# A change to a kernel

A Trainium2 kernel in raw Bass. Each change is traced through the code before it is run; then its result is given, and at the end why.

## The inputs

From the reference program:

~~~python
D_MODEL = 1024
BATCH = 1
SEQ = 256
DEPTH = 1
MIX_WIDTH = D_MODEL
ATT_HEADS = 8
ATT_HEAD_DIM = 64
ATT_W = ATT_HEADS * ATT_HEAD_DIM
ROPE_DIM = ATT_HEAD_DIM // 4
ROPE_THETA = 500000.0
MOBA_BLOCK = 256
MOBA_TOPK = 3
Q_BLOCK = 64
MLSTM_HEADS = 4
MLSTM_QK_DIM = 64
MLSTM_V_DIM = 128
ML_QK_W = MLSTM_HEADS * MLSTM_QK_DIM
ML_V_W = MLSTM_HEADS * MLSTM_V_DIM
MLSTM_CHUNK = 64
D_FF = 4 * D_MODEL
EPS = 1e-6
IN_SPLITS = (ATT_W, ATT_W, ATT_W, ML_QK_W, ML_QK_W, ML_V_W, ML_V_W, MLSTM_HEADS, MLSTM_HEADS)
IN_WIDTH = 3 * ATT_W + 2 * ML_QK_W + 2 * ML_V_W + 2 * MLSTM_HEADS
DEPTH_2 = 2
ATTN_HEADS = 4
HEAD_DIM = 64
ATTN_W = ATTN_HEADS * 2 * HEAD_DIM
ROT_DIM = HEAD_DIM // 4
Q_BLOCK_2 = 128
CONV_W = 512
CONV_K = 31
D_FF_2 = ((int(math.ceil(8 * D_MODEL / 3)) + 255) // 256) * 256
N_BRANCH = 2
Q_OFF = 0
K_OFF = Q_OFF + ATTN_W
V_OFF = K_OFF + ATTN_W
C_OFF = V_OFF + ATTN_W
G_OFF = C_OFF + 2 * CONV_W
N_IN = G_OFF + N_BRANCH * D_MODEL
N_MOD = 6
def setup_inputs(seed=0):
    out = dict(first_inputs(seed))
    for name, value in second_inputs(seed + 1).items():
        if name != "x":
            out[name + "_2"] = value
    return out
def setup_inputs(seed=0):
    import zlib
    import numpy as np
    out = dict(_drawn_inputs(seed))
    spreads = {}
    factors = {'b_igate': 28.357,
     'g_mlstm_out': 3.505,
     'g_mix_post': 3.405,
     'g_mlp_pre': 4.018,
     'g_mlp_post': 4.231,
     'ada_b_2': 3.423,
     'norm1_g_2': 8.0,
     'lambda_q1_2': 6.925,
     'lambda_k1_2': 5.012,
     'subln_g_2': 38.71,
     'dw_conv_b_2': 25.402,
     'conv_ln_g_2': 45.947,
     'conv_ln_b_2': 43.769,
     'norm2_g_2': 8.0,
     'final_g_2': 32.152,
     'lambda_q2_2': 2.698}
    for name, (base, spread) in spreads.items():
        noise = np.random.default_rng([zlib.crc32(name.encode()), seed]).standard_normal(out[name].shape)
        drawn = base * np.exp(spread * noise) if base else spread * noise
        out[name] = __import__('jax').numpy.asarray(drawn.astype(out[name].dtype))
    for name, factor in factors.items():
        out[name] = (out[name] * factor).astype(out[name].dtype)
    return out
~~~

## The kernel

This version passes the check below. Parts that the changes do not touch are left out, as marked.

~~~python
from contextlib import ExitStack
import numpy as np
import concourse.bass as bass
from concourse import mybir
F32 = mybir.dt.float32
F32R = mybir.dt.float32r
I32 = mybir.dt.int32
ALU = mybir.AluOpType
ACT = mybir.ActivationFunctionType
AX = mybir.AxisListType
P = 128
S = 256
TT = S // P
D = 1024
KD = D // P
GF = 512
GT = GF // P
CK = 4
RING = 3
LEAD = 2
# ... lines 21 to 32 left out
TAPS = 31
# ... lines 34 to 36 left out
LAYERS = 2
MODS = 48
ADA_B = 8
ADA_K = P // ADA_B
ADA_T = MODS // ADA_B
ADA_W = ADA_T * P
ADA_RING = 4
ADA_P = D // ADA_K
LAMBDA_INIT = [0.8 - 0.6 * float(np.exp(-0.3 * l)) for l in range(LAYERS)]
MAGIC = 1.5 * 2.0 ** 23
# ... lines 47 to 52 stand in the diff
C_UP = C_ADD + 3 * P
C_ALL = C_UP + 3 * P
def constants():
    c = np.zeros((P, C_ALL), np.float32)
    i = np.arange(P)
    c[:, C_ID:C_ID + P] = np.eye(P)
# ... lines 59 to 67 left out
    c[:, C_ADD:C_ADD + P] = tri
    c[:, C_ADD + 2 * P:C_ADD + 3 * P] = tri
# ... lines 70 to 73 left out
class Tally:
    def __init__(self):
        self.n = {}
    def __call__(self, name, by=1):
        self.n[name] = self.n.get(name, 0) + by
        return self.n[name]
    def seen(self, name):
        return self.n.get(name, 0)
class Own:
    def __init__(self, eng, sem, steps):
        self.eng, self.sem, self.steps, self.n, self.last = eng, sem, steps, Tally(), None
# ... lines 85 to 89 left out
    def settle(self):
        self.eng.wait_ge(self.sem(self.last[0]), self.last[1])
def plan(t):
    chunks, groups = [], {}
    def group(name, w, cols, tiles, start=0):
        _, ids = groups.setdefault(name, (len(groups), []))
        for k in range(start, tiles, CK):
            nk = min(CK, tiles - k)
            rows = w[k * P:(k + nk) * P, :]
            parts, at = [], 0
            for lo, n in cols:
                parts.append((at, n, rows[:, lo:lo + n].rearrange("(k p) f -> p k f", p=P)))
                at += n
            ids.append(len(chunks))
            chunks.append((nk, parts))
# ... lines 105 to 107 left out
    for start in (0, CK):
        for n in range(2):
            group(("out", n), t["w_out"][0], [(n * GF, GF)], start + CK, start)
# ... lines 111 to 129 left out
def two_blocks(nc, t, consts, out):
# ... lines 131 to 139 left out
    for window, count, share in stages:
# ... lines 141 to 143 left out
    pack, srcs = {}, [
# ... lines 145 to 151 left out
    for name, ap, tiles in srcs:
        pack[name] = (NROW, ap, tiles)
        NROW += tiles
    NMOD = LAYERS * MODS
    landed, count = [], [0] * RING
# ... lines 157 to 160 left out
    for name, (_, ids) in groups.items():
# ... lines 162 to 164 left out
    with ExitStack() as ctx:
        def sb(name, shape, dt=F32, on=ctx):
            return on.enter_context(nc.sbuf_tensor(name, shape, dt))
# ... lines 168 to 170 left out
        def sem(name):
            if name not in sems:
                sems[name] = nc.alloc_semaphore(name)
            return sems[name]
        gate_rows_dram = nc.dram_tensor("gate_rows_dram", [MH, 2 * S], F32).ap()
        mm = ps("mm", [P, 4, GF])
        pa = ps("pa", [P, GF])
        pv = [ps(f"pv{i}", [P, GF]) for i in range(3)]
        cst = sb("cst", [P, C_ALL])
# ... lines 180 to 187 left out
        gain0 = sb("gain0", [P, KD])
# ... lines 189 to 197 left out
        act_hi = sb("act_hi", [P, KD, S], F32R)
        act_lo = sb("act_lo", [P, KD, S], F32R)
        hf = sb("hf", [P, 4, S])
        sq = sb("sq", [P, KD, S])
# ... lines 202 to 210 left out
        swap1 = sb("swap1", [P, KD, S], on=swapped)
# ... lines 212 to 222 left out
        rows = sb("rows", [P, P], on=start)
        adab = sb("adab", [P, P], on=start)
        c_rows = sb("c_rows", [P, ADA_K], on=start)
        c_wide = sb("c_wide", [P, P], on=start)
        cwr = sb("cwr", [P, LAYERS, GF], on=start)
        posi = sb("posi", [1, 2 * S], I32, on=start)
        posf = sb("posf", [1, 2 * S], on=start)
# ... lines 230 to 240 left out
        acol = sb("acol", [P, TT, 4], on=mixA)
# ... lines 242 to 247 left out
        v2 = sb("v2", [P, TT, GF], on=mixB)
        gates = sb("gates", [P, 16, S], on=mixB)
        cu = sb("cu", [P, GT, S + TAPS - 1], on=mixB)
# ... lines 251 to 260 left out
        outt = sb("outt", [P, TT, D], on=last)
# ... lines 262 to 265 left out
        cT = adabT[:, NMOD:NMOD + ADA_P]
        ident = cst[:, C_ID:C_ID + P]
        blocks = cst[:, C_BLK:C_BLK + ADA_B]
        ones = cst[:, C_ONE:C_ONE + P]
        def pcols(name):
            at, _, tiles = pack[name]
            return parT[:, at:at + tiles]
        def banks(name):
            g = groups[name][0]
            return mm[:, 2 * (g % 2):2 * (g % 2) + 2, :]
# ... lines 276 to 278 left out
            g = groups[name][0]
            return f"group_free{g % 2}", g // 2 + 1
        ahead_of_norm = [("out", 1), ("down", 1)] + [(l, stage, 1) for l in range(LAYERS) for stage in ("out", "down")]
        todoA = [(("in", 2), 1)] + [(("in", g), j) for g in (3, 4, 5) for j in range(2)]
        def todoB(l):
# ... lines 284 to 290 stand in the diff
        def _(sp):
            sp.dma_start(cst[:, 0:C_ADD], consts[:, 0:C_ADD]).then_inc(sem("squares_loaded"), 16)
            for half in range(2):
# ... lines 294 to 301 stand in the diff
                    l, k = j // ADA_P, j % ADA_P
                    if j >= ADA_RING:
                        sp.wait_ge(sem("ada_used"), j - ADA_RING + 1)
# ... lines 305 to 317 stand in the diff
                    continue
                for at, w, src in parts:
                    sp.dma_start(raw[:, c % RING, 0:nk, at:at + w], src).then_inc(sem(f"raw_loaded{c % RING}"), 16)
            for i in range(4):
                kh, tt = i // TT, i % TT
                sp.wait_ge(sem(f"out_ready{kh}"), tt + 1)
                f = slice(kh * GF, kh * GF + GF)
                sp.dma_start(out[0, tt * P:tt * P + P, f], outt[:, tt, f]).then_inc(sem("stored"), 16)
            sp.wait_ge(sem("stored"), 64)
        @block.tensor
        def _(pe):
            n = Tally()
            def bank(i):
                used = n.seen(f"bank{i}")
                n(f"bank{i}")
                if used:
                    pe.wait_ge(sem(f"bank{i}_free"), used)
                return pa if i == "a" else pv[i]
            def full(ins, i):
                ins.then_inc(sem(f"bank{i}_full"), 1)
                filled(i)
            def wait(name, by=1):
                pe.wait_ge(sem(name), n(name, by))
# ... lines 341 to 345 left out
            def tile_products(b0, slot, kk, k, tiles, acts, ends, which=range(3)):
                pairs = products(slot, acts)
                for f in tiles:
                    o = mm[:, b0 + f // 2, (f % 2) * S:(f % 2) * S + S]
                    fs = slice(f * P, f * P + P)
                    for i, (w, a) in enumerate(pairs):
                        if i in which:
                            ins = pe.matmul(o, w[:, kk, fs], a[:, k, :], start=(k == 0 and i == 0 and f % 2 == 0),
                                            stop=(ends and i == len(pairs) - 1), skip_group_check=True)
                return ins
            def begin(name, j):
# ... lines 357 to 360 left out
                if whole[c]:
                    pe.wait_ge(sem(f"raw_loaded{c % RING}"), landed[c])
                elif c > 0:
                    pe.wait_ge(sem("lo_done"), int(splits[c]))
            def chunk(name, j, *acts, token_major=False, ready=None, per=1):
                g, ids = groups[name]
                c = ids[j]
                nk = chunks[c][0]
                begin(name, j)
                b0 = 2 * (g % 2)
                for kk in range(nk):
                    k = CK * j + kk
                    if ready == "norm_ready":
                        if c == 0 and kk < nk - 1:
                            wait("first_lo_ready")
                        elif c == 0:
                            pe.wait_ge(sem("lo_done"), 1)
                        wait("norm_hi_ready")
                        tile_products(b0, c % RING, kk, k, range(GT), acts, False, (0, 1))
                        wait("norm_ready")
                        ins = tile_products(b0, c % RING, kk, k, range(GT), acts, j == len(ids) - 1 and kk == nk - 1, (2,))
                        continue
                    if ready and k % per == 0:
                        wait(ready)
                    ends = j == len(ids) - 1 and kk == nk - 1
                    if token_major:
                        for tt in range(TT):
                            tok = slice(tt * P, tt * P + P)
                            for i, (w, a) in enumerate(products(c % RING, acts)):
                                ins = pe.matmul(mm[:, b0 + tt, :], a[:, k, tok], w[:, kk, :], start=(k == 0 and i == 0),
                                                stop=(ends and i == 2), skip_group_check=True)
                    elif not (name in ahead_of_norm and j == len(ids) - 1):
                        ins = tile_products(b0, c % RING, kk, k, range(GT), acts, ends)
                if name in ahead_of_norm and j == len(ids) - 1:
                    for tiles, done in (((0, 1), "half_done"), ((2, 3), None)):
                        for kk in range(nk):
                            if kk == nk - 1 and done is None:
                                if name == last_product:
                                    wait("sq_added")
                                    n("sq_ready", 2)
                                    token_sums((0,))
                                else:
                                    sums_of_added()
                            ins = tile_products(b0, c % RING, kk, CK * j + kk, tiles, acts, kk == nk - 1)
                        if done:
                            ins.then_inc(sem(done), 1)
                ins.then_inc(sem("mm_done"), 1)
            def ada_sums(l, tiles):
                if tiles[0] == 0:
                    pe.wait_ge(sem("ada_used"), (l + 1) * ADA_P)
                b = bank(2) if tiles[0] == 0 else pv[2]
                for f in tiles:
                    ins = pe.matmul(b[:, f:MODS:ADA_T], ada_acc[:, l, f * P:(f + 1) * P], blocks, start=(f == 0), stop=True, skip_group_check=True)
                if tiles[-1] == ADA_T - 1:
                    full(ins, 2)
            def product(name, *acts, **kw):
                for j in range(len(groups[name][1])):
                    chunk(name, j, *acts, **kw)
            def sum_squares():
                bank("a")
                for pair in range(KD // 2):
                    wait("sq_ready")
                    for k in (2 * pair, 2 * pair + 1):
                        ins = pe.matmul(pa[:, 0:S], ones, sq[:, k, :], start=(k == 0), stop=(k == KD - 1))
                full(ins, "a")
            def token_sums(tiles):
                for k in tiles:
                    for tt in range(TT):
                        ins = pe.matmul(bank("a")[:, tt:tt + 1] if (k, tt) == (0, 0) else pa[:, tt:tt + 1], sq[:, k, tt * P:tt * P + P],
                                        ones[:, 0:1], start=(k == 0 and tt == 0), stop=(k == KD - 1), skip_group_check=True)
                return ins
            def sums_of_added():
                bank("a")
                wait("sq_added")
                pe.matmul(pa[:, 0:S], ones, sq[:, 0, :], start=True, stop=False)
                n("sq_ready", 2)
            def sum_squares_late(last=((6,), (7,)), between=None):
                for tiles in ((4, 5),) + last:
                    if between and tiles == last[0]:
                        between()
                    wait("sq_ready")
                    for k in tiles:
                        ins = pe.matmul(pa[:, 0:S], ones, sq[:, k, :], start=False, stop=(k == KD - 1))
                full(ins, "a")
            def keep_warm(count=WARM, i=1):
                if n.seen(f"bank{i}"):
# ... lines 447 to 452 stand in the diff
                if u == 4:
                    pe.wait_ge(sem("rope_done"), n.seen("rope_done"))
                q, k = qk[r, u // 2, :], qk[r, 4 + u // 2, :]
                pe.matmul(b[:, 0:P], q[:, 0:P], k[:, 0:P], start=True, stop=True)
                full(pe.matmul(b[:, P:3 * P], q[:, P:S], k, start=True, stop=True), 0)
            turned = []
            def turn(p):
                wait("probs_ready")
                b = bank(1)
                turned.append(n.seen("bank1"))
                for i in range(3):
                    ins = pe.transpose(b[:, i * P:(i + 1) * P], p[:, i * P:(i + 1) * P], ident)
                full(ins, 1)
            def apply_v(pt, v, f0, width, r0, last):
                pe.wait_ge(sem("bank1_free"), turned.pop(0))
                b = bank(2) if r0 == 0 else pv[2]
# ... lines 469 to 471 left out
                if last:
                    full(ins, 2)
            def head_squares():
                wait("hsq_ready")
                full(pe.matmul(bank("a")[:, 0:S], ones, sq[:, 0, :], start=True, stop=True), "a")
# ... lines 477 to 508 stand in the diff
            full(pe.matmul(pa[:, 0:S], ones, sq[:, 0, :], start=True, stop=True), "a")
            chunk(("in", 1), 1, act_hi, act_lo)
            chunk(("in", 2), 0, act_hi, act_lo, token_major=True)
            wait("rstd_ready")
            b = bank(0)
            for tt in range(TT):
                ins = pe.matmul(b[:, tt:tt + 1], rstd[0:1, 0, tt * P:tt * P + P], ones[0:1, 0:1], start=(tt == 0), stop=True, skip_group_check=True)
            wait("lam_ready")
            full(pe.matmul(b[:, TT:TT + LAYERS], ones[0:1, :], lams[0:1, 8:8 + LAYERS], start=False, stop=True, skip_group_check=True), 0)
            wait("hng_ready")
            pe.wait_ge(sem("gate_weights_loaded"), 64)
            b = bank(2)
# ... lines 521 to 526 left out
            def m_scores(h):
                b = bank(0)
                r = slice(QK * (h % 2), QK * (h % 2) + QK)
# ... lines 530 to 532 left out
            def m_sums(h):
                wait("mweights_ready")
                b = bank(2)
                w = pM[:, h % 2, :]
                f = slice(h * P, (h + 1) * P)
# ... lines 538 to 541 left out
                sums_at.append(filled.seen(2))
            def out_pieces(half, ks):
                name = ("out", half)
                g, ids = groups[name]
                for k in ks:
                    j, kk = divmod(k, CK)
                    if kk == 0:
# ... lines 549 to 551 left out
                    ins = tile_products(2 * (g % 2), ids[j] % RING, kk, k, range(GT), ((att_hi, att_lo), (act_hi, act_lo))[j], k == KD - 1)
                    if kk == CK - 1:
                        ins.then_inc(sem("mm_done"), 1)
            for i in range(UNITS):
                if i < len(todoA):
                    name, j = todoA[i]
                    chunk(name, j, act_hi, act_lo, token_major=name in (("in", 2), ("in", 4)))
# ... lines 559 to 571 left out
                if i == 3:
                    wait("gate_rows_ready")
                    b = bank("a")
# ... lines 575 to 686 left out
            for tiles in ((4, 5), (6,), (7,)):
                wait("sq_ready")
# ... lines 689 to 692 left out
        def _(act):
            a = Own(act, sem, "act_step")
            n = Tally()
            def wait(name, by=1):
                act.wait_ge(sem(name), n(name, by))
            def full(i):
                wait(f"bank{i}_full")
                return pa if i == "a" else pv[i]
            def split(c):
                if c >= NCH or whole[c]:
                    return
                act.wait_ge(sem(f"raw_loaded{c % RING}"), landed[c])
                if c >= RING:
                    act.wait_ge(sem("mm_done"), c - RING + 1)
                nk = chunks[c][0]
                a(act.activation(hi[:, c % RING, 0:nk, :], raw[:, c % RING, 0:nk, :], ACT.Copy), "hi_done")
            def steps(name):
                for c in groups[name][1]:
                    split(c + LEAD)
# ... lines 712 to 714 left out
            def evacuate(name, dst, func=ACT.Copy, scale=1.0):
                a(act.activation(dst, complete(name), func, scale=scale), *freed(name))
# ... lines 717 to 728 left out
            def rstd_from(width, eps, slot, n=S, i="a"):
                log_tables()
                b = full(i)
                a(act.activation(rstd[:, slot, 0:n], b[:, 0:n], ACT.Ln, scale=1.0 / width, bias=small[:, eps:eps + 1]), f"bank{i}_free")
                a.settle()
                a(act.activation(rstd[:, slot, 0:n], rstd[:, slot, 0:n], ACT.Exp, scale=-0.5), "rstd_ready")
            def squares_of_x(ready="x_ready"):
                log_tables()
                for pair in range(KD // 2):
                    wait(ready)
                    k = slice(2 * pair, 2 * pair + 2)
                    a(act.activation(sq[:, k, :], x[:, k, :], ACT.Square), "sq_ready")
            def squares_early():
                log_tables()
                for k in (slice(0, 2), slice(2, 4)):
                    wait("x_ready")
                    a(act.activation(sq[:, k, :], x[:, k, :], ACT.Square), "sq_ready")
            def squares_late(name):
                for k in (slice(4, 6), slice(6, 7), slice(7, 8)):
# ... lines 748 to 751 left out
                    a(act.activation(sq[:, k, :], x[:, k, :], ACT.Square), "sq_ready")
            def high_of_norm(src, shift=None, tiles=range(KD)):
                for k in tiles:
                    wait("hf_ready")
                    bias = shift[:, k:k + 1] if shift is not None else 0.0
                    a(act.activation(act_hi[:, k, :], src(k), ACT.Identity, bias=bias), "norm_hi_ready")
            def high(src, dst, ready, done, scale=1.0):
                wait(ready)
                a(act.activation(dst, src, ACT.Copy, scale=scale), done)
            def exps(u, s, p):
                wait("max_ready")
                i = u % 2
                for q, (lo_, hi_) in enumerate(((0, P), (P, 3 * P))):
                    a(act.activation(p[:, i, lo_:hi_], s[:, i, lo_:hi_], ACT.Exp, scale=-1.0, bias=small[:, 2 + 2 * i + q:3 + 2 * i + q],
# ... lines 766 to 799 stand in the diff
            act.sem_inc(sem("turns_ready"), 1)
            evacuate(("in", 0), qk1[:, 0:4, :])
            wait("c_loaded")
            a(act.activation(ca[:, 0, :], cT, ACT.Exp, scale=-1.0), "c_exp_ready")
            split(second_in[0] + LEAD)
# ... lines 805 to 808 left out
            split(second_in[1] + LEAD)
            for k in range(4):
                a(act.activation(hng[:, k, :], x[:, k, :], ACT.Copy, scale=gain0[:, k:k + 1]))
# ... lines 812 to 814 left out
            a.settle()
            wait("swap_cleared")
            half = QK // 8
            for dst, src in ((0, half), (half, 0)):
                act.dma_start(swap1[dst:dst + half, 4:8, :], qk1[src:src + half, 4:8, :]).then_inc(sem("keys_swapped"), 16)
            for k in range(4, KD):
                a(act.activation(hng[:, k, :], x[:, k, :], ACT.Copy, scale=gain0[:, k:k + 1]), "hng_ready" if k == KD - 1 else None)
            log_tables()
            split(groups[("in", 2)][1][0] + LEAD)
# ... lines 824 to 826 left out
            a.settle()
            a(act.activation(gate[:, 2, :], gate[:, 2, :], ACT.Exp, scale=-1.0))
            a.settle()
            a(act.activation(gate[:, 2, :], gate[:, 2, :], ACT.Ln, bias=1.0), "softplus_ready")
            exp_tables()
            def m_exps(h):
                wait("mexp_arg_ready")
                a(act.activation(sM[:, h % 2, :], sM[:, h % 2, :], ACT.Exp))
                a(act.activation(emA[:, h % 2, :], bcA[:, h, S:2 * S], ACT.Exp, scale=2.0), "mexp_done")
            def m_sums_out(h):
                b = pv[2]
                act.wait_ge(sem("bank2_full"), sums_at[h])
                a(act.activation(sq[:, 0, :], b[:, 0:S], ACT.Square), "hsq_ready")
                a(act.activation(bcA[:, h, 0:S], b[:, S:2 * S], ACT.Square), "den_ready")
                if h >= 2:
                    act.wait_ge(sem("of_ready"), MH + h - 1)
                a(act.activation(hmA[:, h % 2, :], b[:, 0:S], ACT.Copy), "bank2_free", sums_at[h])
            def m_root(h):
# ... lines 845 to 847 left out
                a(act.activation(rstd[:, i, :], emA[:, i, :], ACT.Ln, scale=1.0 / P))
                a.settle()
                a(act.activation(rstd[:, i, :], rstd[:, i, :], ACT.Exp, scale=-0.5), "rstd_ready")
            def m_high(h):
                high(hf[:, h % 2, :], act_hi[:, 4 + h, :], "of_ready", "act_hi_ready")
            def rooted_tokens(name, dst):
                src = complete(name)
                for tt in range(TT):
                    a(act.activation(dst[:, tt, :], src[:, tt, :], ACT.Copy, scale=token_root[:, tt:tt + 1]), *(freed(name) if tt == TT - 1 else ()))
            for i in range(UNITS):
                if i < len(todoA):
                    name, j = todoA[i]
                    split(groups[name][1][j] + LEAD)
                else:
# ... lines 862 to 864 left out
                    a(act.activation(mo[:, :, :], mo[:, :, :], ACT.Tanh, scale=0.5), "mo_ready")
# ... lines 866 to 944 left out
            for l in range(LAYERS):
# ... lines 946 to 961 left out
                def head_squared(h):
                    act.wait_ge(sem("bank2_full"), heads_at[l * ATTN_HEADS + h])
# ... lines 964 to 968 left out
                def heads_rstd(h, src, name):
# ... lines 970 to 973 left out
                    a(act.activation(hs[:, h, :], hs[:, h, :], ACT.Exp, scale=-0.5), "heads_ready")
                for i in range(UNITS):
# ... lines 976 to 981 left out
                    split(groups[name][1][j] + LEAD)
                    if i % 2 == 0:
                        wait("r_ready")
                        for q, (lo_, hi_) in enumerate(((0, P), (P, 3 * P))):
                            a(act.activation(pB[:, 0, lo_:hi_], pB[:, 0, lo_:hi_], ACT.Copy, scale=small[:, 14 + q:15 + q]), "first_scaled")
                    if i % 2 == 1 and i >= 3:
                        head_squared((i - 3) // 2)
                        if i == UNITS - 1:
                            heads_rstd(slice(0, 2), hs[:, 0:2, :], None)
# ... lines 991 to 997 left out
                heads_rstd(2, full("a")[:, 0:S], "banka_free")
# ... lines 999 to 1003 left out
                heads_rstd(3, full("a")[:, 0:S], "banka_free")
                wait("centred")
                a(act.activation(csq[:, :, :], cacc[:, :, :], ACT.Square), "csq_ready")
# ... lines 1007 to 1010 left out
                for half in range(2):
                    steps((l, "conv", half))
                    for pair in (2 * half, 2 * half + 1):
                        k = slice(2 * pair, 2 * pair + 2)
                        high(gates[:, k, :], act_hi[:, k, :], "mixed_ready", "mixed_hi_ready", scale=0.5)
                for c in out_chunks(l)[:-1]:
                    split(c + LEAD)
                squares_early()
                split(out_chunks(l)[-1] + LEAD)
# ... lines 1020 to 1022 left out
                split(groups[(l, "ffn", 0)][1][0] + LEAD)
                for g in range(11):
                    split(groups[(l, "ffn", g)][1][1] + LEAD)
                    a(act.activation(sq[:, 0:2, :], complete((l, "ffn", g))[:, 0, :], other(ACT.Silu)), "silu_gate_ready")
                    split(groups[(l, "ffn", g)][1][1] + 1 + LEAD)
                    high(sq[:, 4:6, :], u_hi[:, 2 * g:2 * g + 2, :], "u_f32_ready", "u_hi_ready")
                for c in groups[(l, "down", 0)][1][1:]:
                    split(c + LEAD)
                for c in groups[(l, "down", 1)][1]:
                    split(c + LEAD)
                    if c == groups[(l, "down", 1)][1][0]:
                        squares_early()
                squares_late((l, "down", 1))
            rstd_from(D, 0, 1, TT)
            a.settle()
            for tt, i in enumerate((1, "a")):
                a(act.activation(outt[:, tt, GF:], full(i)[:], ACT.Copy, scale=rstd[:, 1, tt:tt + 1]), "out_ready1")
# ... lines 1040 to 1053 stand in the diff
                    pool.dma_start(pairs[0:1, l, i // 2, i % 2, :], t[name][l:l + 1, :]).then_inc(sem("lam_loaded"), 16)
            p(pool.memset(wg[:, :, :], 0.0))
            p.settle()
            for i, (r, col, bias) in enumerate(((0, 3072, "b_igate"), (F0, 3072 + MH, "b_fgate"))):
                pool.dma_start(wg[:, :, r:r + MH], t["w_in"][0, :, col:col + MH].rearrange("(k p) f -> p k f", p=P)).then_inc(sem("gate_weights_loaded"), 16)
                pool.dma_start(gbias[:, i:i + 1], t[bias].rearrange("o h -> h o")).then_inc(sem("gate_weights_loaded"), 16)
            def swap_dims(qk, swap, name, heads=range(2)):
                pool.wait_ge(sem(freed(name)[0]), freed(name)[1])
                g, half = name[-1], QK // 8
                k = slice(4 * g, 4 * g + 4)
# ... lines 1064 to 1072 stand in the diff
                last = ("down", 1) if l == 0 else (l - 1, "down", 1)
                pool.wait_ge(sem("mm_done"), groups[last][1][-1] + 1)
                p(pool.memset(swap2[:, :, :], 0.0))
                p.settle()
                for g in (0, 1):
                    swap_dims(qk2, swap2, (l, "in", g))
        @block.vector
        def _(dve):
            v = Own(dve, sem, "dve_step")
            n = Tally()
            def wait(name, by=1):
                dve.wait_ge(sem(name), n(name, by))
            def full(i):
                wait(f"bank{i}_full")
                return pv[i]
            def link(ins, name=None, value=None):
                v(ins, name, value)
                v.settle()
            def split(c):
                if c >= NCH or whole[c]:
                    return
                dve.wait_ge(sem("hi_done"), int(splits[c]))
                nk = chunks[c][0]
                v(dve.tensor_tensor(lo[:, c % RING, 0:nk, :], raw[:, c % RING, 0:nk, :], hi[:, c % RING, 0:nk, :].bitcast(F32),
                                    ALU.subtract), "lo_done")
            def ada_columns(l):
                mc = slice(l * MODS, (l + 1) * MODS)
                link(dve.tensor_tensor(modT[:, mc], full(2)[:, 0:MODS], adabT[:, mc], ALU.add), "bank2_free")
# ... lines 1101 to 1108 left out
            def advance(c, pieces_first=False):
                if not pieces_first:
                    split(c + LEAD)
# ... lines 1112 to 1114 left out
                if pieces_first:
                    split(c + LEAD)
# ... lines 1117 to 1126 left out
            def low(src, d_hi, d_lo, hi_done, done, scale=None, shift=None):
                wait(hi_done)
                h = d_hi.bitcast(F32)
                if scale is not None:
                    ins = dve.scalar_tensor_tensor(out=d_lo, in0=src, scalar=scale, in1=h, op0=ALU.mult, op1=ALU.subtract)
                elif shift is not None:
                    ins = dve.scalar_tensor_tensor(out=d_lo, in0=src, scalar=shift, in1=h, op0=ALU.add, op1=ALU.subtract)
                else:
                    ins = dve.tensor_tensor(d_lo, src, h, ALU.subtract)
                v(ins, done)
            def normalise(gain, slot, dst, shift=None, between=None):
# ... lines 1138 to 1142 left out
                for k in range(KD):
# ... lines 1144 to 1148 left out
                    if k >= 4:
                        v.settle()
                    v(dve.scalar_tensor_tensor(out=dst(k), in0=x[:, k, :], scalar=gain[:, k:k + 1], in1=rstd[:, slot, :],
                                               op0=ALU.mult, op1=ALU.mult), "hf_ready")
                    pending.append(k)
# ... lines 1154 to 1157 left out
                v.settle()
            def conv_work(l):
                for j, k in [(j, 2 * part + a) for part in range(2) for j in range(TAPS) for a in range(2)]:
                    w = convw[:, GT * l + k, j:j + 1]
                    src = cu[:, k, j:j + S]
                    name = "conv_done" if j == TAPS - 1 else f"conv_step{k}"
                    if j == 0:
                        v(dve.tensor_scalar(cacc[:, k, :], src, w, pcols(("convb", l))[:, k:k + 1], ALU.mult, ALU.add), name)
                    else:
                        dve.wait_ge(sem(f"conv_step{k}"), v.n.seen(f"conv_step{k}"))
                        v(dve.scalar_tensor_tensor(out=cacc[:, k, :], in0=src, scalar=w, in1=cacc[:, k, :], op0=ALU.mult, op1=ALU.add), name)
                    yield
            def softmax_max(u, s):
                b = full(0)
                i = u % 2
                for q, (lo_, hi_) in enumerate(((0, P), (P, 3 * P))):
                    v(dve.tensor_tensor_reduce(out=s[:, i, lo_:hi_], in0=b[:, lo_:hi_], in1=cst[:, C_ADD + lo_:C_ADD + hi_], scale=-SCALE,
                                               scalar=FAR, op0=ALU.add, op1=ALU.min, accum_out=small[:, 2 + 2 * i + q:3 + 2 * i + q]),
                      "bank0_free" if q else None)
                v.settle()
                dve.sem_inc(sem("max_ready"), 1)
            def rope(qk, swap, blk, names):
# ... lines 1180 to 1184 left out
                for j in [j for j in range(4) if "qqkk"[j] in names]:
                    z = hf[:, 0:2, :]
                    k = slice(2 * j, 2 * j + 2)
# ... lines 1188 to 1199 left out
                ang, tmp, r = tabs[:, i, 0:S], hf[:, 0, :], hf[:, 1, :]
                link(dve.scalar_tensor_tensor(out=r, in0=tmp, scalar=-TWO_PI[2], in1=r, op0=ALU.mult, op1=ALU.add))
                link(dve.tensor_scalar(ang, r, BEFORE_PI, -BEFORE_PI, ALU.min, ALU.max))
                link(dve.scalar_tensor_tensor(out=r, in0=ang, scalar=-1.0, in1=ang, op0=ALU.mult, op1=ALU.max))
                link(dve.tensor_scalar(tabs[:, i, S:2 * S], r, -1.0, PI / 2, ALU.mult, ALU.add), "angles_ready")
            v(dve.memset(small[:, 0:1], EPS))
# ... lines 1206 to 1217 stand in the diff
                else:
                    dve.wait_ge(sem("hi_done"), 1)
# ... lines 1220 to 1241 stand in the diff
            for pair in range(1, KD // 2):
                wait("sq_ready")
                link(dve.tensor_tensor(sq[:, 0:2, :], sq[:, 0:2, :], sq[:, 2 * pair:2 * pair + 2, :], ALU.add))
            v(dve.tensor_tensor(sq[:, 0, :], sq[:, 0, :], sq[:, 1, :], ALU.add), "sq_added")
            b = full(0)
            v(dve.tensor_copy(parT[:], b[:, 0:NROW]))
            link(dve.tensor_copy(adabT[:], b[:, P:P + NMOD + ADA_P]), "bank0_free")
            dve.sem_inc(sem("c_loaded"), 1)
            split(first_in[1] + LEAD)
# ... lines 1251 to 1264 left out
            v(dve.tensor_scalar(convw[:], full(2)[:, 0:32 * LAYERS * GT].rearrange("p (i j) -> p i j", j=32)[:, :, 0:TAPS], 0.5, None, ALU.mult), "bank2_free")
# ... lines 1266 to 1275 left out
            rope(qk1, swap1, 0, "q")
            b = full(0)
            v(dve.tensor_copy(nlam[:], b[:, TT:TT + LAYERS]))
            link(dve.tensor_copy(token_root[:], b[:, 0:TT]), "bank0_free")
            dve.sem_inc(sem("token_root_ready"), 1)
            rope(qk1, swap1, 0, "k")
            dve.wait_ge(sem("const_loaded"), 16)
# ... lines 1283 to 1299 left out
            def low_of_heads(h):
                low(hf[:, h % 2, :], att_hi[:, h, :], att_lo[:, h, :], "act_hi_ready", "act_ready")
                v.settle()
# ... lines 1303 to 1306 left out
            v(dve.tensor_tensor(gate[:, 1, :], b[F0:F0 + MH, 0:S], rstd[F0:F0 + MH, 0, :], ALU.mult), "bank2_free")
# ... lines 1308 to 1311 left out
            dve.sem_inc(sem("gates_biased"), 1)
# ... lines 1313 to 1321 left out
            def m_weights(h):
# ... lines 1323 to 1326 left out
                dve.sem_inc(sem("mweights_ready"), 1)
# ... lines 1328 to 1331 left out
            def m_total(h):
                i = h % 2
                dve.wait_ge(sem("banka_full"), squares_at[1 + h])
                link(dve.scalar_tensor_tensor(out=emA[:, i, :], in0=emA[:, i, :], scalar=EPS * P, in1=pa[:, 0:S], op0=ALU.mult, op1=ALU.add), "banka_free", squares_at[1 + h])
                dve.sem_inc(sem("head_sum_ready"), 1)
# ... lines 1337 to 1350 left out
            def take_heads(h):
                v(dve.tensor_copy(hf[:, h % 2, :], full(2)[:, 0:S]), "bank2_free")
                v.settle()
                dve.sem_inc(sem("of_ready"), 1)
            for i in range(UNITS):
# ... lines 1356 to 1365 left out
                if i == 6:
                    rooted(("in", 5), mo)
                    v.settle()
                    dve.sem_inc(sem("mo_rooted"), 1)
                if i == 3:
                    dve.wait_ge(sem("banka_full"), squares_at[0])
                    link(dve.tensor_copy(acol[:].rearrange("p t h -> p (t h)"), pa[:, 0:8]), "banka_free", squares_at[0])
# ... lines 1373 to 1400 left out
            def add_squares(rest):
                wait("sq_ready", 2)
# ... lines 1403 to 1443 left out
            wait("sq_ready", 4)
# ... lines 1445 to 1447 left out
            def relu_up(g):
# ... lines 1449 to 1453 left out
                dve.sem_inc(sem("relu_ready"), 1)
# ... lines 1455 to 1476 left out
            def update(name, half, gain):
                src = banks(name)
                for f in range(GT):
# ... lines 1480 to 1491 left out
                    if f % 2 and not (half and f == 3):
                        v.settle()
                        dve.sem_inc(sem("x_ready"), 1)
            for l in range(LAYERS):
# ... lines 1496 to 1566 left out
                link(dve.tensor_scalar(hf[:, 2, :], full(0)[:, 0:S], 1.0 / GF, None, ALU.mult), "bank0_free")
# ... lines 1568 to 1595 left out
                for g in range(11):
# ... lines 1597 to 1600 left out
                    dve.sem_inc(sem("u_f32_ready"), 1)
# ... lines 1602 to 1627 left out
def kernel(**inputs):
# ... lines 1629 to 1640 left out
    consts = nc.dram_tensor("constants_dram", c.shape, _mybir.dt.float32, kind="ExternalInput").ap()
# ... lines 1642 to 1645 left out
~~~

## The check

Each version is built for the chip and then run in the instruction-level simulator with its race detector on. The run must end, and the outputs must be finite and agree with the reference within bounds. A version can fail by a data race, a semaphore race, a deadlock, NaN or inf, wrong values, a read of memory that it has not written, or a refusal by the build. The simulator fills memory that was never written with NaN and refuses most reads of bytes that still belong to an earlier tile.

## Change 1, to the kernel above

~~~diff
--- before.py
+++ after.py
@@ -47,6 +47,7 @@
 TWO_PI = (6.28125, 0.0019350051879882812, 3.0199157663446332e-07)
 PI = float(np.float32(np.pi))
 BEFORE_PI = 3.1415925
+X_BANKS = (0, 1, 2, "a")
 C_ID, C_ONE = 0, P
 C_FREQ, C_BLK = 2 * P, 2 * P + 1
 C_ADD = C_BLK + ADA_B
@@ -284,7 +285,10 @@
             return [((l, "in", g), j) for g in (5, 6, 7, 8) for j in range(2)]
         def out_chunks(l):
             return sorted(groups[(l, "out", 0)][1] + groups[(l, "out", 1)][1])
-        filled, heads_at, sums_at, squares_at = Tally(), [], [], []
+        filled, heads_at, sums_at, squares_at, x_at = Tally(), [], [], [], []
+        def x_tile(k):
+            i = X_BANKS[k // 2]
+            return (pa if i == "a" else pv[i])[:, (k % 2) * S:(k % 2) * S + S]
         last_product = (LAYERS - 1, "down", 1)
         block = ctx.enter_context(nc.Block())
         @block.sync
@@ -294,8 +298,6 @@
                 f = slice(half * D // 2, (half + 1) * D // 2)
                 for tt in range(TT):
                     sp.dma_start(xin[:, tt, f], t["x"][0, tt * P:tt * P + P, f]).then_inc(sem(f"x_loaded{half}"), 16)
-            sp.dma_start(posi[0:1, 0:S], t["positions"]).then_inc(sem("pos_loaded"), 16)
-            sp.dma_start(posi[0:1, S:2 * S], t["positions_2"]).then_inc(sem("pos_loaded"), 16)
             j = 0
             for c, (nk, parts) in enumerate(chunks):
                 while j < pieces and ada_pos[j] + 3 == c:
@@ -305,13 +307,20 @@
                     src = t["ada_w_2"][l, k * ADA_K:(k + 1) * ADA_K, :].rearrange("k (b f) -> (k b) f", b=ADA_B)
                     sp.dma_start(ada_raw[:, j % ADA_RING, :], src).then_inc(sem(f"ada_loaded{j % ADA_RING}"), 16)
                     j += 1
+                if c == RING:
+                    sp.dma_start(posi[0:1, 0:S], t["positions"]).then_inc(sem("pos_loaded"), 16)
+                    sp.dma_start(posi[0:1, S:2 * S], t["positions_2"]).then_inc(sem("pos_loaded"), 16)
+                    for r, ap, tiles in list(pack.values())[2::2]:
+                        sp.dma_start(rows[r:r + tiles, :], ap.rearrange("(r p) -> r p", p=P)).then_inc(sem("params_loaded"), 16)
+                    sp.dma_start(adab[0:NMOD, :], t["ada_b_2"].rearrange("l (r p) -> (l r) p", p=P)).then_inc(sem("params_loaded"), 16)
+                    for lo_, hi_ in ((0, 16), (16, TAPS)):
+                        sp.dma_start(cwr[lo_:hi_, :, :], t["dw_conv_w_2"][:, lo_:hi_].rearrange("l j o c -> j (l o) c")).then_inc(sem("conv_weights_loaded"), 16)
+                    sp.dma_start(cst[:, C_ADD:], consts[:, C_ADD:]).then_inc(sem("const_loaded"), 16)
                 if c >= RING:
                     if whole[c - RING]:
                         sp.wait_ge(sem("mm_done"), c - RING + 1)
                     else:
                         sp.wait_ge(sem("lo_done"), int(splits[c - RING]))
-                if c == 2:
-                    sp.dma_start(cst[:, C_ADD:], consts[:, C_ADD:]).then_inc(sem("const_loaded"), 16)
                 if c == 0:
                     for kk in range(nk):
                         sp.dma_start(raw[:, 0, kk, :], parts[0][2][:, kk, :]).then_inc(sem(f"first_raw_loaded{kk}"), 16)
@@ -447,6 +456,9 @@
                     pe.wait_ge(sem(f"bank{i}_free"), n.seen(f"bank{i}"))
                 for _ in range(count):
                     pe.matmul(pv[i][:, 0:S], ident, cst[:, C_ID:C_ID + S], start=True, stop=True)
+            def warm_up(count):
+                for _ in range(count):
+                    pe.matmul(mm[:, 2, 0:S], ident, cst[:, C_ID:C_ID + S], start=True, stop=True)
             def scores(qk, u):
                 b = bank(0)
                 r = slice(QK * (u % 2), QK * (u % 2) + QK)
@@ -477,32 +489,34 @@
             pe.wait_ge(sem("squares_loaded"), 16)
             pe.wait_ge(sem("first_gain_loaded"), 16)
             full(pe.transpose(bank(2)[:, 0:KD], rows[0:KD, :], ident[0:KD, 0:KD]), 2)
-            for j in range(4):
+            warm_up(2)
+            for j, i in enumerate(X_BANKS):
                 if j % 2 == 0:
                     pe.wait_ge(sem(f"x_loaded{j // 2}"), 16 * TT)
-                i = 2 * (j % 2)
                 b = bank(i)
                 for a, k in enumerate((2 * j, 2 * j + 1)):
                     for tt in range(TT):
                         ins = pe.transpose(b[:, a * S + tt * P:a * S + tt * P + P], xin[:, tt, k * P:(k + 1) * P], ident)
                 full(ins, i)
-            chunk(("in", 0), 0, act_hi, act_lo, ready="norm_ready")
+                x_at.append(filled.seen(i))
+            warm_up(1)
+            for j in range(2):
+                chunk(("in", 0), j, act_hi, act_lo, ready="norm_ready")
             wait("positions_ready")
             full(pe.matmul(bank(1)[:], ones[0:1, :], posf[0:1, :], start=True, stop=True), 1)
-            pe.wait_ge(sem("params_loaded"), 16 * len(srcs[::2]))
+            pe.wait_ge(sem("params_loaded"), 16 * len(srcs[2::2]) + 16)
             pe.wait_ge(sem("more_params_loaded"), 16 * len(srcs[1::2]))
             b = bank(0)
             pe.transpose(b[:, 0:NROW], rows[0:NROW, :], ident[0:NROW, 0:NROW])
             pe.transpose(b[:, P:P + NMOD], adab[0:NMOD, :], ident[0:NMOD, 0:NMOD])
             wait("c_rows_ready")
             full(pe.transpose(b[:, P + NMOD:P + NMOD + ADA_P], c_wide[0:ADA_P, :], ident[0:ADA_P, 0:ADA_P]), 0)
-            chunk(("in", 0), 1, act_hi, act_lo, ready="norm_ready")
+            chunk(("in", 1), 0, act_hi, act_lo)
             pe.wait_ge(sem("conv_weights_loaded"), 32)
             b = bank(2)
             for i in range(LAYERS * GT):
                 ins = pe.transpose(b[:, 32 * i:32 * i + TAPS], cwr[0:TAPS, i // GT, (i % GT) * P:(i % GT + 1) * P], ident[0:TAPS, 0:TAPS])
             full(ins, 2)
-            chunk(("in", 1), 0, act_hi, act_lo)
             bank("a")
             wait("sq_added")
             n("sq_ready", 4)
@@ -766,34 +780,39 @@
                                      accum_out=small[:, 6 + 2 * i + q:7 + 2 * i + q]), "exp_done")
             def take_turned(pt):
                 a(act.activation(pt, full(1)[:, 0:3 * P], ACT.Copy), "bank1_free")
-            for r, ap, tiles in list(pack.values())[::2]:
-                act.dma_start(rows[r:r + tiles, :], ap.rearrange("(r p) -> r p", p=P)).then_inc(sem("params_loaded" if r else "first_gain_loaded"), 16)
-            act.dma_start(adab[0:NMOD, :], t["ada_b_2"].rearrange("l (r p) -> (l r) p", p=P)).then_inc(sem("params_loaded"), 16)
-            for lo_, hi_ in ((0, 16), (16, TAPS)):
-                act.dma_start(cwr[lo_:hi_, :, :], t["dw_conv_w_2"][:, lo_:hi_].rearrange("l j o c -> j (l o) c")).then_inc(sem("conv_weights_loaded"), 16)
+            r, ap, tiles = pack["g_mix_pre"]
+            act.dma_start(rows[r:r + tiles, :], ap.rearrange("(r p) -> r p", p=P)).then_inc(sem("first_gain_loaded"), 16)
             def first_high(kk):
                 act.wait_ge(sem(f"first_raw_loaded{kk}"), 16)
                 a(act.activation(hi[:, 0, kk, :], raw[:, 0, kk, :], ACT.Copy), "hi_done" if kk == CK - 1 else "first_hi_ready")
             def high_of_x(k):
                 if k % 2 == 0:
-                    wait("x_tiles_ready")
-                a(act.activation(act_hi[:, k, :], x[:, k, :], ACT.Copy, scale=gain0[:, k:k + 1]), "norm_hi_ready")
+                    act.wait_ge(sem(f"bank{X_BANKS[k // 2]}_full"), x_at[k // 2])
+                a(act.activation(act_hi[:, k, :], x_tile(k), ACT.Copy, scale=gain0[:, k:k + 1]), "norm_hi_ready")
+            def take_x(j):
+                i, k = X_BANKS[j], slice(2 * j, 2 * j + 2)
+                src = (pa if i == "a" else pv[i])[:].rearrange("p (a s) -> p a s", a=2)
+                a(act.activation(sq[:, k, :], src, ACT.Square), "sq_ready")
+                a(act.activation(x[:, k, :], src, ACT.Copy), f"bank{i}_free", x_at[j])
             log_tables()
             wait("gain_ready")
-            for k in (0, 2):
+            for k in range(3):
                 high_of_x(k)
-                high_of_x(k + 1)
-                first_high(k)
-                first_high(k + 1)
-            high_of_x(4)
+            for kk in range(CK):
+                first_high(kk)
+                if kk < CK - 1:
+                    high_of_x(3 + kk)
             split(1)
-            for k in range(5, KD):
+            for k in (6, 7):
                 high_of_x(k)
-            for pair in range(KD // 2):
-                k = slice(2 * pair, 2 * pair + 2)
-                a(act.activation(sq[:, k, :], x[:, k, :], ACT.Square), "sq_ready")
+            split(2)
+            for j in range(KD // 2):
+                take_x(j)
+            n("bank1_full")
+            n("banka_full")
+            a.n("bank1_free")
+            a.n("banka_free")
             first_in, second_in = groups[("in", 0)][1], groups[("in", 1)][1]
-            split(first_in[0] + LEAD)
             split(first_in[1] + LEAD)
             a(act.activation(tabs[:, :, 0:S], full(1)[:].rearrange("p (a s) -> p a s", a=2), ACT.Copy, scale=cst[:, C_FREQ:C_FREQ + 1]), "bank1_free")
             a.settle()
@@ -1040,14 +1059,17 @@
         @block.gpsimd
         def _(pool):
             p = Own(pool, sem, "pool_step")
+            pool.wait_ge(sem("x_loaded1"), 16 * TT)
             pool.dma_start(c_rows[0:ADA_P, :], t["c_2"][0].rearrange("(r p) -> r p", p=ADA_K)).then_inc(sem("c_rows_loaded"), 16)
             for r, ap, tiles in list(pack.values())[1::2]:
                 pool.dma_start(rows[r:r + tiles, :], ap.rearrange("(r p) -> r p", p=P)).then_inc(sem("more_params_loaded"), 16)
-            pool.wait_ge(sem("pos_loaded"), 32)
-            p(pool.tensor_copy(posf[0:1, :], posi[0:1, :]), "positions_ready")
             pool.wait_ge(sem("c_rows_loaded"), 16)
             p(pool.tensor_copy(c_wide[0:ADA_P, :].rearrange("r (k b) -> r k b", b=ADA_B),
                                c_rows[0:ADA_P, :].unsqueeze(2).to_broadcast([ADA_P, ADA_K, ADA_B])), "c_rows_ready")
+            pool.wait_ge(sem("banka_full"), 1)
+            p(pool.memset(swap1[:, :, :], 0.0), "swap_cleared")
+            pool.wait_ge(sem("pos_loaded"), 32)
+            p(pool.tensor_copy(posf[0:1, :], posi[0:1, :]), "positions_ready")
             pairs = lamr[:].rearrange("o (l c) i d -> o l c i d", c=2)
             for i, name in enumerate(("lambda_q1_2", "lambda_k1_2", "lambda_q2_2", "lambda_k2_2")):
                 for l in range(LAYERS):
@@ -1064,9 +1086,7 @@
                 for h in heads:
                     for dst, src in ((QK * h, QK * h + half), (QK * h + half, QK * h)):
                         pool.dma_start(swap[dst:dst + half, k, :], qk[src:src + half, k, :]).then_inc(sem(f"swapped{g}"), 16)
-            pool.wait_ge(sem("x_tiles_ready"), 4)
-            p(pool.memset(swap1[:, :, :], 0.0), "swap_cleared")
-            p.settle()
+            pool.wait_ge(sem("swap_cleared"), 1)
             swap_dims(qk1, swap1, ("in", 0))
             swap_dims(qk1, swap1, ("in", 1), range(1, 2))
             for l in range(LAYERS):
@@ -1206,12 +1226,6 @@
             v(dve.memset(small[:, 1:2], EPS_SUB), "eps_ready")
             link(dve.tensor_copy(gain0[:], full(2)[:, 0:KD]), "bank2_free")
             dve.sem_inc(sem("gain_ready"), 1)
-            def take_x(j):
-                i = 2 * (j % 2)
-                b = full(i)
-                v(dve.tensor_copy(x[:, 2 * j:2 * j + 2, :], b[:].rearrange("p (a s) -> p a s", a=2)), f"bank{i}_free")
-                v.settle()
-                dve.sem_inc(sem("x_tiles_ready"), 1)
             def first_low(kk):
                 if kk < CK - 1:
                     wait("first_hi_ready")
@@ -1220,22 +1234,20 @@
                 v(dve.tensor_tensor(lo[:, 0, kk, :], raw[:, 0, kk, :], hi[:, 0, kk, :].bitcast(F32), ALU.subtract),
                   "lo_done" if kk == CK - 1 else "first_lo_ready")
             def low_of(k):
-                low(x[:, k, :], act_hi[:, k, :], act_lo[:, k, :], "norm_hi_ready", "norm_ready", scale=gain0[:, k:k + 1])
-            take_x(0)
-            take_x(1)
+                low(x_tile(k), act_hi[:, k, :], act_lo[:, k, :], "norm_hi_ready", "norm_ready", scale=gain0[:, k:k + 1])
             low_of(0)
-            take_x(2)
-            first_low(0)
-            take_x(3)
             low_of(1)
-            first_low(1)
-            for k in (2, 3):
-                low_of(k)
-                first_low(k)
-            low_of(4)
+            for kk in range(CK):
+                first_low(kk)
+                if kk < CK - 1:
+                    low_of(2 + kk)
             split(1)
             for k in range(5, KD):
                 low_of(k)
+            n("bank0_full")
+            n("bank2_full")
+            v.n("bank0_free")
+            v.n("bank2_free")
             first_in, second_in = groups[("in", 0)][1], groups[("in", 1)][1]
             split(first_in[0] + LEAD)
             wait("sq_ready", 1)
~~~

### Trace

1. Diff in order.
- Adds `X_BANKS`, `x_at` and `x_tile(k)`: the x transposes go to pv0, pv1, pv2 and pa, and are read from PSUM.
- SP: `posi`, the `[2::2]` parameter rows, `adab`, `cwr` and `cst[:, C_ADD:]` are issued at `c == RING`.
- PE: `warm_up` into mm bank 2; the x loop over four banks; ("in",0) chunks 0 and 1 back to back; ("in",1) chunk 0 before the conv transposes; a new `params_loaded` count.
- ACT: only the first gain row is loaded; highs come from PSUM; `take_x` squares and copies; tally corrections.
- Pool: a wait on `x_loaded1`; the `swap1` clear moves behind `banka_full` >= 1; `posf` moves later.
- DVE: `take_x` goes, lows read PSUM, tally corrections.

2. Fill counts. The gain transposes fill pv2 first, so `filled` for bank 2 is 1. The x loop fills 0 (1), 1 (1), 2 (2), a (1), so `x_at` is [1,1,2,1]. For j=2, `bank(2)` waits `bank2_free` >= 1, given by DVE's `gain0` copy. ACT's even-k waits are bank0>=1, bank1>=1, bank2>=2, banka>=1. Each names the right fill. Could an ACT increment of `bank2_free` meet the >=1 wait? ACT frees pv2 only after fill 2, which comes after that wait. No.

3. Later counts. ACT bumps `n("bank1_full")` and `n("banka_full")`, so its `full(1)` for `tabs` waits 2, the positions fill, and `rstd_from` waits banka 2. DVE bumps bank0 to 1 and bank2 to 2 (gain plus x); its `full(0)` waits 2 (the parameter transposes) and `full(2)` for `convw` waits 3. All match PE. `take_x` passes an explicit value, and the bumps on `a.n` and `v.n` assume that an explicit value skips the tally. The body of `Own.__call__` is left out. `m_total` and `m_sums_out` pass explicit values the same way for banks whose releases are shared between engines, which fits. On that reading the settles after `bank1_free` and `banka_free` on ACT, and after `bank0_free` on DVE, wait for 2, the true counts.

4. May PE overwrite a bank while DVE's `low_of` still reads it, since ACT alone frees it? For pv0: ACT's copy frees it at 1, and PE's next write is the parameter transpose. Before that PE runs both chunks of ("in",0), with `wait("norm_ready")` for each kk, 8 in all. `norm_ready` 8 is DVE's `low_of(7)`, behind all lows in its queue. The positions matmul (pv1), the conv transposes (pv2) and the squares matmul (pa) also follow. Closed by those eight waits.

5. Is an x tile read before PE has written it? DVE has no direct wait on bank fulls. `low_of(k)` waits `norm_hi_ready` k+1, incremented by ACT's `high_of_x(k)`, itself behind the bank wait. Ordered through ACT. `scalar_tensor_tensor` has one PSUM input (`in0`), with `h` in SBUF, which the Trainium skill's PSUM page allows for VectorE.

6. Order of highs and lows. ACT: x0, x1, x2, fh0, x3, fh1, x4, fh2, x5, fh3, split(1), x6, x7, split(2), then the takes. DVE: low0, low1, fl0, low2, fl1, low3, fl2, low4, fl3, split(1), low5..7, split(2), the `sq_ready` sums. Each DVE item has its producer in ACT's list, and ACT waits on nothing from DVE after `gain_ready` until split(3). split(3) waits `mm_done` 1, PE's first chunk, which needs `norm_ready` 4 and `lo_done` 1. No cycle. `lo_done` runs 1 (fl3), 2, 3 for chunks 0, 1, 2.

7. Does sharing a bank between two readers matter? While DVE runs low0 on pv0 columns 0-255, ACT may run x1 on pv0 columns 256-511; nothing orders them, and `take_x(0)` can overlap a low as well. The Trainium skill's PSUM page says ScalarE and VectorE reads of one bank and quadrant together collide on silicon. No bytes are written by either, so no memory value depends on the order. Whether the check's detector counts read beside read as a bank conflict is not shown. This remains open, as a possible data race.

8. `x` is now written by ACT. The first `hng` reads of x are on ACT after the `tabs` copy and its `a.settle()`, which waits for a later ACT instruction on the in-order queue. PE's `bank("a")` waits `banka_free` 1, the last x copy, and later DVE readers of x come behind that chain. `sq` is written by the takes with four `sq_ready` increments; DVE takes 1+1+1+1, and PE's bare `n("sq_ready", 4)` keeps its own tally.

9. SP moves. `params_loaded` receives one increment per `srcs[2::2]` entry plus `adab`: 16*len + 16, equal to PE's wait. The first entry goes to `first_gain_loaded` through `pack["g_mix_pre"]`; the `srcs` list is left out, but a row base of 0 with 8 tiles fits `rows[0:KD]`. `cwr` gets 2 DMAs, 32. `pos_loaded` 32. `const_loaded` 16 still precedes DVE's wait. The block stands before chunk 3's `lo_done` >= 1 wait, so PE's needs do not hang on themselves. The c=3 ada waits rest on left-out positions.

10. Pool. `swap1`'s clear used to wait for `x_tiles_ready` 4, perhaps because it shares space with `xin`. Does `banka_full` >= 1 cover every read of `xin`? It is attached to the last of the 16 x transposes, and the skill's PSUM page says MATMULs complete in program order. Yes. `swap_cleared` >= 1 replaces the settle. `x_loaded1` reaches 32 unconditionally. `posf` waits 32, issued by SP without a Pool dependency; PE needs `positions_ready` only after both chunks.

11. `warm_up` reads `cst` columns 0-255, loaded under `squares_loaded`, already awaited by PE. It writes mm bank 2; ("in",1) later starts that bank with `start=True` on the same engine. No stale sum remains.

12. The conv transposes now follow ("in",1) chunk 0, which needs `lo_done` 3 from DVE's split(2), placed before DVE's first `sq_ready` wait. DVE reaches `convw` only after `sq_added` and fill 2 of bank 0, both available. No cycle on the printed lines.

13. Weighing. No certain fault was found: counts, release order and load counts agree. The riskiest new access is DVE's low reading a bank that ACT frees, closed by PE's eight `norm_ready` waits. The residual risk is the ACT and DVE overlapping reads of one bank, possible only if the detector treats two reads as a conflict. The forecast is a pass.

Verdict before the run: it passes the check (chance of passing: 69 in 100).

### Result

The version failed with a data race.

~~~text
PsumBankConflict: PSUM bank conflict (core 0): DVE READ(pv0) and the earlier Activation READ(pv0) both use PSUM bank 5, partitions 0-31, and nothing orders them: the earlier instruction is Activation instruction #3 and engine DVE is only synchronized with Activation instructions through #2.
Prior Instruction I-9174 : ACT Activation out=[dt.float32r@act_hi_set+256:[[2048, 128], [1, 256]]] in=[dt.float32@pv0_set+256:[[512, 128], [1, 256]], 0, dt.float32@gain0_set+1:[[8, 128], [1, 1]], 0] func=ActivationFunctionType.Copy  update:S[norm_hi_ready]++1
Current Instruction I-10464 : DVE TensorScalarPtr wait:S[norm_hi_ready]>=1 out=[dt.float32r@act_lo_set:[[2048, 128], [1, 256]]] in=[dt.float32@pv0_set:[[512, 128], [1, 256]], dt.float32@gain0_set:[[8, 128], [1, 1]], dt.float32@act_hi_set:[[2048, 128], [1, 256]]] op0=AluOpType.mult reverse0=False op1=AluOpType.subtract reverse1=False apply_transpose=False is_tensor_scalar_addr=False is_scalar_tensor_tensor=True is_tensor_tensor_scan=False negate_second_output=False  update:S[norm_ready]++1
~~~

## Trying a fix

Step 7 found it: DVE's `low_of(0)` waits only for `norm_hi_ready` 1, so ACT's `high_of_x(1)`, Activation #3, is unordered on `pv0`, bank 5. The same slip stands in each even low and in `take_x`; readers must alternate in both directions.

~~~diff
--- before.py
+++ after.py
@@ -792,4 +792,5 @@
             def take_x(j):
                 i, k = X_BANKS[j], slice(2 * j, 2 * j + 2)
+                act.wait_ge(sem("norm_ready"), 2 * j + 2)
                 src = (pa if i == "a" else pv[i])[:].rearrange("p (a s) -> p a s", a=2)
                 a(act.activation(sq[:, k, :], src, ACT.Square), "sq_ready")
@@ -1235,4 +1236,6 @@
                   "lo_done" if kk == CK - 1 else "first_lo_ready")
             def low_of(k):
+                if k % 2 == 0:
+                    dve.wait_ge(sem("norm_hi_ready"), k + 2)
                 low(x_tile(k), act_hi[:, k, :], act_lo[:, k, :], "norm_hi_ready", "norm_ready", scale=gain0[:, k:k + 1])
             low_of(0)
~~~

Each pair's two highs now precede its lows, and its lows precede `take_x`. All eight highs and `split(2)` stand before the first take, so the waits for `norm_hi_ready` 2, 4, 6, 8 and `norm_ready` 2, 4, 6, 8 form no cycle, and the tallies keep their counts. The left-out body of `Own.__call__` and the left-out aliasing of buffers could still hide a second fault, so a pass is likely but not sure. Chance of passing: 80 in 100.

The patched version passed the check.

The run confirms that both waits together leave no conflict that the check reports; neither wait was tested alone, and the patched version was not run on a chip. The patch cures the fault without surplus order: each bank's reads go highs, lows, take. It gives up the overlap of a low with the next high, or with a take, on one bank. The reads from PSUM stay.

## Why change 1 failed

The case turns on bank and quadrant, whichever columns are read; the message names bank 5, partitions 0-31, although its two reads address disjoint columns of `pv0`, and the PSUM page cited in the trace gives the rule, adding that colliding reads mostly return wrong data. On a chip the two reads could raise `PSUM_COLLISION` if they overlap in time. Before the change DVE's `take_x` alone read the x transposes from PSUM, and highs and lows read `x[:, k, :]` in SBUF.

The trace in hindsight. Step 7 found the exact pair and left it open. It cited the collision warning, then wrote "No bytes are written by either, so no memory value depends on the order" and made the verdict hang on whether the detector counts reads. The same PSUM page contradicts that sentence, since colliding readers mostly get wrong data. Step 13 repeated the error by calling the risk conditional and forecasting a pass.

The printed code was enough. Steps 4 and 5 checked overwriting by PE and reading before PE's write, which are sound but do not order the two readers. A list of the readers of each bank would have shown ACT's highs, DVE's lows and ACT's takes, with two orders missing. The patched version supplies both, one by a wait on DVE and one by a wait on ACT.

To carry over. When a change lets two of TensorE, ScalarE and VectorE access the same PSUM bank, list every access by bank and quadrant and require an order between accesses of different engines to the same bank and quadrant, even if both only read and their columns are disjoint.
